# A change to a kernel

A Trainium2 kernel in Tile. Each change is traced through the code before it is run; then its result is given, and at the end why.

## The inputs

From the reference program:

~~~python
D_MODEL = 1024
BATCH = 1
SEQ = 512
DEPTH = 2
CHUNK = 64
D_MIX = D_MODEL
D_ATTN = D_MIX // 2
D_RG = D_MIX // 4
D_S5 = D_MIX - D_ATTN - D_RG
ATTN_HEAD_DIM = 64
ATTN_HEADS = D_ATTN // ATTN_HEAD_DIM
N_PREV_CHUNKS = 8
BAND = (N_PREV_CHUNKS + 1) * CHUNK
REL_CLIP = 128
RG_CONV_WIDTH = 4
RG_BLOCKS = 4
RG_BLOCK_DIM = D_RG // RG_BLOCKS
RG_C = 8.0
S5_GROUP_DIM = 16
S5_GROUPS = D_S5 // S5_GROUP_DIM
S5_STATE = 64
D_IN = 3 * D_ATTN + 2 * D_RG + D_S5
FFN_DIM = 2816
N_EXPERTS = 8
TOP_K = 2
EXPERT_DIM = 2816
EXPERT_BLOCK = 128
N_DENSE = (DEPTH + 1) // 2
N_MOE = DEPTH // 2
EPS = 1e-6
kernel_name = "hybrid_chunk_attn_rglru_s5_moe"
_first_inputs = setup_inputs
_narrow_inputs = setup_inputs
~~~

The reference program's inputs, by name, type and shape:

~~~text
x: float32 [1, 512, 1024]
norm_mix_g: float32 [2, 1024]
w_in: float32 [2, 1024, 2304]
attn_rel_bias: float32 [2, 8, 257]
rg_conv_w: float32 [2, 4, 256]
rg_conv_b: float32 [2, 256]
rg_wx: float32 [2, 4, 64, 64]
rg_bx: float32 [2, 256]
rg_wa: float32 [2, 4, 64, 64]
rg_ba: float32 [2, 256]
rg_lambda: float32 [2, 256]
s5_a_re: float32 [2, 16, 64]
s5_a_im: float32 [2, 16, 64]
s5_log_dt: float32 [2, 16]
s5_b_re: float32 [2, 16, 64, 16]
s5_b_im: float32 [2, 16, 64, 16]
s5_c_re: float32 [2, 16, 16, 64]
s5_c_im: float32 [2, 16, 16, 64]
s5_d: float32 [2, 256]
s5_w_glu: float32 [2, 256, 256]
g_group: float32 [2, 1024]
w_out: float32 [2, 1024, 1024]
norm_ffn_g: float32 [2, 1024]
ffn_w1: float32 [1, 1024, 2816]
ffn_w3: float32 [1, 1024, 2816]
ffn_w2: float32 [1, 2816, 1024]
moe_router: float32 [1, 1024, 8]
moe_w1: float32 [1, 8, 1024, 2816]
moe_w3: float32 [1, 8, 1024, 2816]
moe_w2: float32 [1, 8, 2816, 1024]
final_norm_g: float32 [1024]
~~~

## The kernel

This version passes the check below. Parts that the changes do not touch are left out, as marked.

~~~python
import math
from contextlib import ExitStack
import numpy as np
import concourse.bass as bass
import concourse.tile as tile
from concourse import mybir
from concourse.bass import ds
from concourse._compat import with_exitstack
F32 = mybir.dt.float32
F16 = mybir.dt.float16
I32 = mybir.dt.int32
U32 = mybir.dt.uint32
AF = mybir.ActivationFunctionType
OP = mybir.AluOpType
SP = mybir.EngineType.SP
S = 512
D = 1024
NB = S // 128
KD = D // 128
H = 8
FF = 2816
NF = FF // 128
NE = 8
NG = 16
WS = 1024.0
AS = 16.0
GS = 4.0
OUT_S = 1.0 / (WS * AS)
EPS = 1e-6
CAPS = [256, 240, 192, 176, 144, 128, 112, 80]
PAIRS = [(0, 7), (1, 6), (2, 5), (3, 4)]
BASE = [sum(CAPS[:i]) for i in range(NE)]
OVB = sum(CAPS)
def _max_overflow_blocks():
    best = {(0, S): 0}
    state = {(0, 2 * S, S): 0}
    for r in range(NE):
        nxt = {}
        for (_, left, top), nb in state.items():
            for blocks in range(0, (S + 127) // 128 + 1):
                c_min = 0 if blocks == 0 else CAPS[r] + 128 * (blocks - 1) + 1
                if c_min > min(left, top):
                    break
                key = (r + 1, left - c_min, top)
                nxt[key] = max(nxt.get(key, -1), nb + blocks)
        state = nxt
    return max(state.values())
AHEAD = 5
RAW_BUFS = 3
WS_BUFS = 7
T4_BUFS = 26
T2_BUFS = 12
MAXOV = _max_overflow_blocks()
ROWS = OVB + 128 * MAXOV
class Ctx:
    pass
@with_exitstack
def tile_trunk(ctx: ExitStack, tc: tile.TileContext, a: dict, out: bass.AP, dbg=None, upto=99):
    nc = tc.nc
    dbg = dbg or {}
    V, A, P, T, SY = nc.vector, nc.scalar, nc.gpsimd, nc.tensor, nc.sync
    cpool = ctx.enter_context(tc.tile_pool(name="cpool", bufs=1))
    t4p = ctx.enter_context(tc.tile_pool(name="t4p", bufs=T4_BUFS))
    t2p = ctx.enter_context(tc.tile_pool(name="t2p", bufs=T2_BUFS))
    smp = ctx.enter_context(tc.tile_pool(name="smp", bufs=4))
    rawp = ctx.enter_context(tc.tile_pool(name="rawp", bufs=RAW_BUFS))
    wsp = ctx.enter_context(tc.tile_pool(name="wsp", bufs=WS_BUFS))
    psp = ctx.enter_context(tc.tile_pool(name="psp", bufs=8, space=bass.MemoryType.PSUM))
    drp = ctx.enter_context(tc.tile_pool(name="drp", bufs=1, space=bass.MemoryType.DRAM))
    ctx.enter_context(tc.manual_schedule())
    def t4(shape, dt=F32, name="t"):
        return t4p.tile(shape, dt, tag="t4", name=name)
    def t2(shape, dt=F32, name="s"):
        return t2p.tile(shape, dt, tag="t2", name=name)
    def bank(shape=None, name="ps"):
        return psp.tile(shape or [128, 512], F32, tag="b", name=name)
    def sm(cols, dt=F32, name="sm", bufs=4, tag=None):
        return smp.tile([128, cols], dt, tag=tag or f"sm{name}{cols}", name=name, bufs=bufs)
    def dump(name, ap):
        if name in dbg:
            P.dma_start(dbg[name], ap)
    xt = [cpool.tile([128, D], F32, name=f"x{b}") for b in range(NB)]
    cst = cpool.tile([128, a["cst"].shape[1]], F32, name="cst")
    ident = cst[:, 0:128]
    triu = cst[:, 128:256]
    iota = cst[:, 256:512]
    ones = cst[:, 512:640]
    caps_r = cst[:, 640:648]
    base_r = cst[:, 648:656]
    s5p = cpool.tile([128, 3, 16], F32, name="s5p")
    rgp = cpool.tile([128, 2, 2, 8], F32, name="rgp")
    gcol = cpool.tile([128, 2, 2, 2], F32, name="gcol")
    pcn = cpool.tile([128, 3, 16], F32, name="pcn")
    for i, v in enumerate((-0.5, math.e, -1.0)):
        P.memset(pcn[:, i], v)
    gb = {}
    def load_gain(key, ap, q=A):
        gb[key] = t4([128, D], name=f"g{key}")
        q.dma_start(gb[key], bass.AP(tensor=ap.tensor, offset=ap.offset, ap=[[0, 128], [1, D]]))
    A.dma_start(s5p, a["s5p"])
    SY.dma_start(xt[0], a["x"][0:128, :])
    load_gain(("mix", 0), a["norm_mix_g"][0], SY)
    SY.dma_start(cst[:, 0:128], a["cst"][:, 0:128])
    SY.dma_start(xt[1], a["x"][128:256, :])
    def late_loads():
        A.dma_start(rgp, a["rgp"])
        A.dma_start(gcol, a["gcol"])
        A.dma_start(cst[:, 128:], a["cst"][:, 128:])
    chunks = []
    units = []
    W = Ctx()
    W.n_dma = W.n_split = W.pos = 0
    W.raw, W.left, W.done = {}, {}, {}
    def w_add(src, n, to=None):
        c = len(chunks)
        chunks.append((src, n))
        for o in range(0, n, 1024):
            units.append((c, o, min(1024, n - o), to))
    def w_pump(most=1 << 30):
        while W.n_dma < min(most, len(chunks)) and len(W.left) < RAW_BUFS:
            src, n = chunks[W.n_dma]
            t = rawp.tile([128, 2048], F32, tag="raw", name="raw")
            SY.dma_start(t[:, :n], src() if callable(src) else src)
            W.raw[W.n_dma] = t
            W.left[W.n_dma] = (n + 1023) // 1024
            W.n_dma += 1
    def w_split(dst=None):
        c, o, n, _ = units[W.n_split]
        r = W.raw[c][:, o:o + n]
        if dst is None:
            h = wsp.tile([128, 1024], F16, tag="wh", name="wh")
            lo = wsp.tile([128, 1024], F16, tag="wl", name="wl")
            W.done[W.n_split] = (h, lo)
            h, lo = h[:, :n], lo[:, :n]
        else:
            h, lo = dst
        A.activation(h, r, AF.Copy, scale=WS)
        V.scalar_tensor_tensor(lo, r, WS, h, op0=OP.mult, op1=OP.subtract)
        W.n_split += 1
        W.left[c] -= 1
        if W.left[c] == 0:
            del W.left[c], W.raw[c]
            w_pump()
    def w_ahead(n):
        while W.n_split < min(W.pos + n, len(units)) and units[W.n_split][3] is None:
            w_split()
    def w_get(ahead=AHEAD):
        w_ahead(ahead)
        r = W.done.pop(W.pos)
        W.pos += 1
        return r
    def w_to(dst):
        assert W.n_split == W.pos and units[W.n_split][3] is not None
        w_split(dst)
        W.pos += 1
    for l in range(2):
        for c in range(9):
            w_add(a["win"][l, c], 2048)
        for c in range(4):
            w_add(a["wout"][l, c], 2048, to="wo")
        if l == 0:
            for f in range(NF):
                w_add(a["fw13"][f], 2048)
            for c in range(KD):
                w_add(a["fw2"][c, :, 0:2048], 2048)
                w_add(a["fw2"][c, :, 2048:2816], 768)
    w_pump(1)
    for b in (2, 3):
        SY.dma_start(xt[b], a["x"][b * 128:(b + 1) * 128, :])
    w_pump()
    def rsqrt_col(ss, n, inv, tagn):
        v = sm(n, name="rv")
        P.tensor_scalar(v, ss, inv, EPS, op0=OP.mult, op1=OP.add)
        y = sm(n, name=f"rw{tagn}")
        P.tensor_tensor(y, v, pcn[:, 0, 0:n], op=OP.pow)
        return y
    def mul(o, x, y, e=None):
        (e or V).tensor_tensor(o, x, y, op=OP.mult)
    def add(o, x, y, e=None):
        (e or V).tensor_tensor(o, x, y, op=OP.add)
    def sub(o, x, y, e=None):
        (e or V).tensor_tensor(o, x, y, op=OP.subtract)
    tcount = [0]
    def tv(n, dt=F32):
        tcount[0] += 1
        return smp.tile([128, n], dt, tag=f"tv{n}_{dt}", name=f"tv{tcount[0]}", bufs=18)
    RND = 12582912.0
    def fma(o, x, c, y, n):
        t = tv(n)
        P.tensor_scalar(t, x, c, None, op0=OP.mult)
        add(o, t, y, P)
    def horner(x, coef, last, n):
        y = tv(n)
        P.tensor_scalar(y, x, coef[0], coef[1], op0=OP.mult, op1=OP.add)
        for c in coef[2:]:
            mul(y, y, x, P)
            P.tensor_scalar(y, y, c, None, op0=OP.add)
        if last is not None:
            mul(y, y, last, P)
        return y
    def vexp(o, x, n):
        P.tensor_tensor(o, pcn[:, 1, 0:n], x, op=OP.pow)
    def vrcp(o, x, n):
        P.tensor_tensor(o, x, pcn[:, 2, 0:n], op=OP.pow)
    def vround(k):
        P.tensor_scalar(k, k, RND, None, op0=OP.add)
        P.tensor_scalar(k, k, RND, None, op0=OP.subtract)
    def vsincos(so, co, y, n):
# ... lines 209 to 218 left out
        cf = ((0.0, -1 / 3628800.), (1 / 362880., 1 / 40320.), (-1 / 5040., -1 / 720.), (1 / 120., 1 / 24.),
              (-1 / 6., -0.5), (1.0, 1.0))
        sc = sm(2 * n, name="sc", bufs=1).rearrange("p (i n) -> p i n", i=2)
        cc = sm(2 * n, name="cc", bufs=1).rearrange("p (i n) -> p i n", i=2)
        for i in range(2):
            P.memset(sc[:, i], cf[0][i])
# ... lines 225 to 248 left out
    NP = 16
    are, aim, ldt = s5p[:, 0], s5p[:, 1], s5p[:, 2]
    pc = cpool.tile([128, 16, NP], F32, name="pc")
    dt_, ex, sn, cs, a_re, a_im, f_re, f_im, r8, c8, s8 = (pc[:, i] for i in range(11))
    sp4 = cpool.tile([128, 2, 2, 2], F32, name="sp4")
    rgh = cpool.tile([128, 2, 2, 2], F32, name="rgh")
# ... lines 255 to 277 left out
    def small_params2():
# ... lines 279 to 282 left out
        for i in range(3):
            c_, s_ = (c8, s8) if i == 2 else (tv(NP), tv(NP))
            t1 = tv(NP)
            mul(t1, s, s, P)
# ... lines 287 to 290 left out
    def rg_params():
# ... lines 292 to 294 left out
        P.tensor_scalar(lv.rearrange("p (l h) -> p l h", l=2), lam, -1.0, None, op0=OP.mult)
        P.tensor_scalar(z, lv, 0.0, None, op0=OP.max)
        P.tensor_scalar(ng, lv, 0.0, None, op0=OP.min)
        sub(ng, ng, z, P)
        vexp(z, ng, n)
# ... lines 300 to 304 left out
        p = horner(q2, [1 / 17., 1 / 15., 1 / 13., 1 / 11., 1 / 9., 1 / 7., 0.2, 1 / 3., 1.0], q, n)
        P.tensor_scalar(lv, lv, 0.0, None, op0=OP.max)
        fma(p, p, 2.0, lv, n)
        pv = p.rearrange("p (l h) -> p l h", l=2)
# ... lines 309 to 311 left out
    def cmul(o_re, o_im, x_re, x_im, y_re, y_im, tmp, e):
        t1, t2 = tmp
        mul(t1, x_re, y_re, e)
        mul(t2, x_im, y_im, e)
        sub(o_re, t1, t2, e)
        mul(t1, x_re, y_im, e)
        mul(t2, x_im, y_re, e)
        add(o_im, t1, t2, e)
    def s5_prep(l):
        Z = Ctx()
        j = slice(8 * l, 8 * l + 8)
        e = P
        def a0(e=P):
# ... lines 325 to 344 left out
            Z.nci = Z.bb[:, 2]
        big = lambda t: t.unsqueeze(2).to_broadcast([128, 8, 8, 16])
        pwb = lambda i, o: Z.pw[:, i, o:o + 8].rearrange("p k j -> p j k").unsqueeze(3).to_broadcast([128, 8, 8, 16])
        def a1(e=V):
            Z.wb = [t4([128, 8, 8, 16], name=f"wb{i}") for i in range(2)]
            tm = [t4([128, 8, 8, 16], name=f"wbt{i}") for i in range(2)]
            cmul(Z.wb[0], Z.wb[1], big(Z.bb[:, 0]), big(Z.bb[:, 1]), pwb(0, 0), pwb(1, 0), tm, e)
        def a2(e=P):
            Z.ca = [t4([128, 8, 8, 16], name=f"ca{i}") for i in range(2)]
            t1, t2_ = [t4([128, 8, 8, 16], name=f"cat{i}") for i in range(2)]
            cr, ci = Z.bc[:, :, 2], Z.nci
            mul(t1, big(cr), pwb(0, 1), e)
            mul(t2_, big(ci), pwb(1, 1), e)
            add(Z.ca[0], t1, t2_, e)
            mul(t1, big(ci), pwb(0, 1), e)
            mul(t2_, big(cr), pwb(1, 1), e)
            sub(Z.ca[1], t1, t2_, e)
        def a3(e=P):
# ... lines 363 to 365 left out
            E = Z.E
# ... lines 367 to 386 left out
        def a4():
            Z.wbT = [t4([128, 8, 128], name=f"wbT{i}") for i in range(2)]
            for i in range(2):
                for h in range(2):
                    ps = bank([128, 4, 128])
                    for q in range(4):
                        T.transpose(ps[:, q], Z.wb[i][:, 4 * h + q].rearrange("p s c -> p (s c)"), ident)
                    A.activation(Z.wbT[i][:, 4 * h:4 * h + 4], ps, AF.Copy)
            Z.wb = None
        def a5():
            Z.K = [t4([16, 8, 8, 16], name=f"K{i}") for i in range(2)]
            for q in range(2):
# ... lines 399 to 406 left out
                for par in range(2):
                    A.activation(Z.K[par][:, 4 * q:4 * q + 4], pss[par], AF.Copy)
            dd = t2([16, NG, 16], name="dd")
            A.dma_start(dd, a["s5d"][:, l])
# ... lines 411 to 414 left out
        def a6():
            Z.wt = [t4([128, 8, 128], name=f"wt{i}") for i in range(2)]
            for i in range(2):
                P.memset(Z.wt[i], 0.0)
        def a7():
            for i in range(2):
                for k in range(8):
                    A.dma_start(Z.wt[i][16 * k:16 * k + 16, :, 16 * (7 - k):128],
                                Z.K[i][:, :, 0:k + 1].rearrange("p g l c -> p g (l c)"))
            Z.K = None
        Z.steps = [a0, a1, a2, a3, a4, a5, a6, a7]
        return Z
    def mm3(ps, wh, wl, xh, xl, start, stop):
        T.matmul(ps, wh, xh, start=start, stop=False)
        T.matmul(ps, wh, xl, start=False, stop=False)
        T.matmul(ps, wl, xh, start=False, stop=stop)
    def mm3t(ps, xh, xl, wh, wl, start, stop):
        T.matmul(ps, xh, wh, start=start, stop=False)
        T.matmul(ps, xh, wl, start=False, stop=False)
        T.matmul(ps, xl, wh, start=False, stop=stop)
    def split_ps(h, lo, ps, scale):
        A.activation(h, ps, AF.Copy, scale=scale)
        V.scalar_tensor_tensor(lo, ps, scale, h, op0=OP.mult, op1=OP.subtract)
    def norm1(b, g):
        ss = sm(1, name="ss")
        u = t4([128, D], name="u")
        A.activation(u, xt[b], AF.Square, accum_out=ss)
        r = rsqrt_col(ss, 1, 1.0 / D, "n")
        V.scalar_tensor_tensor(u, xt[b], r, g, op0=OP.mult, op1=OP.mult)
        return u
    def norm2(b, u, uh, ul):
        for hf in range(2):
            ps = bank([128, 4, 128])
            for q in range(4):
                T.transpose(ps[:, q], u[:, (4 * hf + q) * 128:(4 * hf + q + 1) * 128], ident)
            split_ps(uh[hf][:, :, b * 128:(b + 1) * 128], ul[hf][:, :, b * 128:(b + 1) * 128], ps, AS)
    def alloc_u(name):
        return [t4([128, 4, 512], F16, name=f"{name}{i}") for i in range(2)]
    def mixer(l, Z, side, n1, n2):
        st = Ctx()
        uh, ul = alloc_u("uh"), alloc_u("ul")
        us_d = drp.tile([256, 8, 64], F32, name=f"usd{l}")
        ys_d = drp.tile([256, 8, 64], F32, name=f"ysd{l}")
        def load_small():
            st.rgw = t2([128, 2, 2, 128], name="rgw")
            A.dma_start(st.rgw, a["rgw"][l])
            st.wg = t2([128, 2, 256], name="wg")
            A.dma_start(st.wg, a["wglu"][l])
            st.ga = t2([128, 512], name="ga_")
            g = a["g_group"][l]
            A.dma_start(st.ga, bass.AP(tensor=g.tensor, offset=g.offset, ap=[[0, 128], [1, 512]]))
        def proj_v(b, ws):
            ps = bank()
            m = slice(b * 128, b * 128 + 128)
            for c, (wh, wl) in enumerate(ws):
                for k in range(KD):
                    w = slice(k * 128, k * 128 + 128)
                    mm3t(ps[:, c * 128:(c + 1) * 128], uh[k // 4][:, k % 4, m], ul[k // 4][:, k % 4, m], wh[:, w], wl[:, w],
                         k == 0, k == KD - 1)
            A.activation(st.v[b // 2][:, b % 2], ps, AF.Copy, scale=OUT_S)
        def proj(out, scale=OUT_S, rr=None):
            wh, wl = w_get()
            ps = bank()
            for k in range(KD):
                w = slice(k * 128, k * 128 + 128)
                mm3(ps, wh[:, w], wl[:, w], uh[k // 4][:, k % 4], ul[k // 4][:, k % 4], k == 0, k == KD - 1)
            A.activation(out, rr(ps) if rr else ps, AF.Copy, scale=scale)
        def rg_conv(i):
            if i == 0:
                st.xc = t4([128, 2, 512], name="xc")
            w = rgp[:, l, i]
            o = st.xc[:, i]
            x0 = st.xr[:, i]
            V.tensor_scalar(o, x0, w[:, 3:4], w[:, 4:5], op0=OP.mult, op1=OP.add)
            for k in (2, 1, 0):
                d = 3 - k
                V.scalar_tensor_tensor(o[:, d:512], x0[:, 0:512 - d], w[:, k:k + 1], o[:, d:512], op0=OP.mult, op1=OP.add)
        def rg_gates(gi):
            t = t4([128, 2, 512], name="tg")
            if gi:
                st.ta = t
            else:
                st.tx = t
            for i in range(2):
                ps = bank()
                T.matmul(ps, st.rgw[:, gi, i], st.xc[:, i], start=True, stop=True)
                A.activation(t[:, i], ps, AF.Tanh, scale=0.5, bias=rgh[:, l, i, gi:gi + 1])
        def rg_a():
            st.a = t4([128, 2, 512], name="ga")
            for i in range(2):
                A.activation(st.a[:, i], st.ta[:, i], AF.Exp, scale=sp4[:, l, i, 1:2], bias=sp4[:, l, i, 1:2])
            for i in range(2):
                A.activation(st.ta[:, i], st.ta[:, i], AF.Tanh, scale=sp4[:, l, i, 0:1], bias=sp4[:, l, i, 0:1])
            V.scalar_tensor_tensor(st.tx, st.tx, 1.0, st.xc, op0=OP.add, op1=OP.mult)
            mul(st.xc, st.a, st.a, P)
        def rg_b():
            V.scalar_tensor_tensor(st.ta, st.xc, 1.0, st.ta, op0=OP.add, op1=OP.mult)
            A.activation(st.ta, st.ta, AF.Sqrt)
            A.activation(st.gate, st.gate, AF.Gelu_apprx_tanh)
        def rg_scan():
            V.scalar_tensor_tensor(st.tx, st.tx, 0.5, st.ta, op0=OP.mult, op1=OP.mult)
            for i in range(2):
                V.tensor_tensor_scan(st.xc[:, i], st.a[:, i], st.tx[:, i], 0.0, op0=OP.mult, op1=OP.add)
            mul(st.gate, st.xc, st.gate, P)
            st.tx = st.a = st.ta = st.xc = None
        def fnorm(y, gi, k0, half):
            F = Ctx()
            def f1():
                F.sq = t4([128, 2, 512], name="sq")
                A.activation(F.sq, y(), AF.Square)
            def f2():
                ps = bank([128, 512])
                for b in range(NB):
                    for i in range(2):
                        T.matmul(ps[:, b:b + 1], F.sq[:, i, b * 128:(b + 1) * 128], ones[:, 0:1], start=(i == 0), stop=(i == 1))
                ss = sm(4, name="fss")
                V.tensor_copy(ss, ps[:, 0:4])
                r = rsqrt_col(ss, 4, half * half / 256.0, "f")
                F.r2 = sm(4, name="fr2")
                V.tensor_scalar(F.r2, r, half * AS, None, op0=OP.mult)
            def f3():
                pr = bank([128, 512])
                for b in range(NB):
                    T.matmul(pr[:, b * 128:(b + 1) * 128], F.r2[:, b:b + 1].to_broadcast([128, 128]), ident, start=True, stop=True)
                for i in range(2):
                    V.scalar_tensor_tensor(F.sq[:, i], y()[:, i], gcol[:, l, gi, i:i + 1], pr, op0=OP.mult, op1=OP.mult)
                A.activation(st.mh[1][:, k0:k0 + 2], F.sq, AF.Copy)
                sub(st.ml[1][:, k0:k0 + 2], F.sq, st.mh[1][:, k0:k0 + 2])
            return f1, f2, f3
        def s5_out():
            A.dma_start(us_d.rearrange("(h p) s c -> p h s c", h=2), st.us)
        def s5_in():
            st.U = t4([128, NG, 64], name="U")
            src = us_d.rearrange("(g ch) s c -> s ch g c", ch=16)
            for k in range(8):
                A.dma_start(st.U[16 * k:16 * k + 16], src[7 - k])
# ... lines 551 to 567 left out
        def s5_scan():
            rr = Z.R.rearrange("p j c -> p (j c)")
            tm = st.dm
            for i in range(2):
                V.tensor_tensor_scan(tm[i][:, 1].rearrange("p j c -> p (j c)"), rr,
                                     tm[i][:, 0].rearrange("p j c -> p (j c)"), 0.0, op0=OP.mult, op1=OP.add)
            st.sp = t4([128, 2, 8, 64], name="s5p_")
            P.memset(st.sp[:, :, :, 0:1], 0.0)
            er, ei = Z.E[:, 0, :, 0:63], Z.E[:, 1, :, 0:63]
            sr, si = tm[0][:, 1, :, 0:63], tm[1][:, 1, :, 0:63]
            cmul(st.sp[:, 0, :, 1:64], st.sp[:, 1, :, 1:64], sr, si, er, ei, (tm[0][:, 0, :, 0:63], tm[1][:, 0, :, 0:63]), P)
            st.dm = None
# ... lines 580 to 592 left out
        def s5_back1():
            dst = ys_d.rearrange("(g ch) s c -> s ch g c", ch=16)
            for s in range(8):
                A.dma_start(dst[s], st.ys[16 * s:16 * s + 16])
        def s5_back2():
            st.yT = t4([128, 2, 512], name="yT")
            A.dma_start(st.yT, ys_d.rearrange("(h p) s c -> p h (s c)", h=2))
        def s5_glu():
            st.y2 = t4([128, 2, 512], name="y2")
            for i in range(2):
                ps = bank()
                for k in range(2):
                    T.matmul(ps, st.wg[:, k, i * 128:(i + 1) * 128], st.yT[:, k], start=(k == 0), stop=(k == 1))
                tg = t2([128, 512], name="tg")
                A.activation(tg, ps, AF.Tanh, scale=0.5)
                yv = st.y2[:, i].rearrange("p (c s) -> p s c", s=8)
                V.scalar_tensor_tensor(yv, tg.rearrange("p (s c) -> p s c", s=8), 1.0,
                                       st.yT[:, i].rearrange("p (s c) -> p s c", s=8), op0=OP.add, op1=OP.mult)
            st.yT = None
        AT, bias, osb = {}, {}, {}
        def load_bias(hp):
            t = t4([128, 2, 512], name="bias")
            A.dma_start(t, a["bias"][l, hp])
            P.memset(t[0:64, :, 448:512], -1e30)
            bias[hp] = t
        def att_s(u):
            hp, qb = divmod(u, 4)
            n = 128 * (qb + 1)
            mx, nm, sl = sm(2, name="mx"), sm(2, name="nm"), sm(2, name="sl", bufs=8)
            sc = t4([128, 2, 512], name="sc")
            for s in range(2):
# ... lines 624 to 626 left out
                V.tensor_tensor_reduce(sc[:, s, :n], ps[:, :n], bias[hp][:, s, 512 - n:512], 1.0, -3.0e38,
                                       op0=OP.add, op1=OP.max, accum_out=mx[:, s:s + 1])
            V.tensor_scalar(nm, mx, -1.0, None, op0=OP.mult)
            for s in range(2):
                A.activation(sc[:, s, :n], sc[:, s, :n], AF.Exp, bias=nm[:, s:s + 1], accum_out=sl[:, s:s + 1])
            AT[u] = (sc, sl)
        def att_t(u):
# ... lines 634 to 637 left out
            for s in range(2):
# ... lines 639 to 641 left out
                if s == 0:
                    A.activation(pT[:, s, :n], ps[:, :n], AF.Copy)
                else:
                    V.tensor_copy(pT[:, s, :n], ps[:, :n])
            V.reciprocal(sl, sl)
            AT[u] = (pT, sl)
        def att_pv(u):
            hp, qb = divmod(u, 4)
            pT, sl = AT.pop(u)
            if hp == 0:
                osb[qb] = t2([128, 512], name="osb")
# ... lines 653 to 658 left out
            mul(osb[qb][:, hp * 128:(hp + 1) * 128].rearrange("p (s d) -> p s d", s=2), po,
                sl.unsqueeze(2).to_broadcast([128, 2, 64]))
        def att_o1(qb):
            ss = sm(1, name="ss")
            o = t2([128, 512], name="o")
            A.activation(o, osb[qb], AF.Square, accum_out=ss)
            r = rsqrt_col(ss, 1, 1.0 / 512, "n")
            V.scalar_tensor_tensor(o, osb[qb], r, st.ga, op0=OP.mult, op1=OP.mult)
            osb[qb] = o
        def att_o2(qb):
            if qb == 0:
                st.mh[0] = t4([128, 4, 512], F16, name="mh0")
                st.ml[0] = t4([128, 4, 512], F16, name="ml0")
            ps = bank([128, 4, 128])
            o = osb.pop(qb)
            for q in range(4):
                T.transpose(ps[:, q], o[:, q * 128:(q + 1) * 128], ident)
            split_ps(st.mh[0][:, :, qb * 128:(qb + 1) * 128], st.ml[0][:, :, qb * 128:(qb + 1) * 128], ps, AS)
        wo = []
        def load_wo():
            t = t4([128, 2, D], F16, name="wo")
            w_to((t[:, 0], t[:, 1]))
            wo.append(t)
        def w_out(b, hf):
            ps = bank()
            c = slice(hf * 512, hf * 512 + 512)
            m = slice(b * 128, b * 128 + 128)
            for k in range(KD):
                kk = (k + 4) % 8
                mm3t(ps, st.mh[kk // 4][:, kk % 4, m], st.ml[kk // 4][:, kk % 4, m], wo[kk][:, 0, c], wo[kk][:, 1, c],
                     k == 0, k == KD - 1)
            V.scalar_tensor_tensor(xt[b][:, c], ps, OUT_S, xt[b][:, c], op0=OP.mult, op1=OP.add)
        def run(key):
            for f in side.pop(key, []):
                f()
        st.v = [t4([128, 2, 512], name=f"v{i}") for i in range(2)]
        g = gb["mix", l]
        u = {0: norm1(0, g)}
        w_ahead(4)
        u[1] = norm1(1, g)
        norm2(0, u.pop(0), uh, ul)
        ws = [w_get(4 - c) for c in range(4)]
        run("start")
        load_small()
        for b in range(NB):
            if b + 2 < NB:
                u[b + 2] = norm1(b + 2, g)
            if b + 1 < NB:
                norm2(b + 1, u.pop(b + 1), uh, ul)
            if b == NB - 1:
                w_ahead(2)
            proj_v(b, ws)
            run(("v", b))
        ws = None
        st.us = t4([128, 2, 8, 64], name="us")
        for i in range(2):
            proj(st.us[:, i].rearrange("p s c -> p c s"), rr=lambda ps: ps.rearrange("p (c s) -> p c s", s=8))
        run("us")
        st.xr = t4([128, 2, 512], name="xr")
        proj(st.xr[:, 0])
        s5_out()
        proj(st.xr[:, 1])
        run("xr")
        st.gate = t4([128, 2, 512], name="gate")
        rg_conv(0)
        proj(st.gate[:, 0])
        rg_conv(1)
        st.xr = None
        s5_in()
        proj(st.gate[:, 1])
        run("gate")
        rg_gates(1)
        st.q, st.k = [None, None], [None, None]
        def qk(i, isk):
            o = st.k if isk else st.q
            if i % 2 == 0:
                o[i // 2] = t4([128, 2, 512], name="k" if isk else "q")
            proj(o[i // 2][:, i % 2], OUT_S if isk else OUT_S * 0.125)
        qk(0, 0)
        rg_gates(0)
        load_bias(0)
        qk(0, 1)
        run("k0")
        rg_a()
        st.mh = [None, t4([128, 4, 512], F16, name="mh1")]
        st.ml = [None, t4([128, 4, 512], F16, name="ml1")]
        f1, f2, f3 = fnorm(lambda: st.gate, 0, 0, 1.0)
        e1, e2, e3 = fnorm(lambda: st.y2, 1, 2, 0.5)
        q = lambda i: qk(i, 0)
        k = lambda i: qk(i, 1)
        pre = {0: [lambda: q(1), rg_b], 1: [lambda: k(1), rg_scan], 4: [lambda: q(2)], 5: [lambda: k(2)],
               8: [lambda: q(3)], 9: [lambda: k(3)]}
        post = {1: [s5_state], 2: [f1, s5_scan], 3: [f2], 4: [f3, s5_y], 5: [s5_back1],
                6: [s5_back2], 8: [s5_glu], 9: [e1], 10: [e2], 11: [e3, load_wo, load_wo],
                12: [load_wo, load_wo, lambda: att_o1(0)],
                13: [load_wo, load_wo, lambda: att_o1(1), lambda: att_o2(0)],
                14: [load_wo, load_wo, lambda: att_o1(2), lambda: w_out(0, 0)],
                15: [lambda: att_o1(3), lambda: att_o2(1), lambda: w_out(0, 1), lambda: att_o2(2), lambda: w_out(1, 0), lambda: att_o2(3)]}
        if l == 0:
            late = {2: [s5_state], 3: [f1, s5_scan], 4: [f2], 5: [f3, s5_y], 6: [s5_back1], 7: [s5_back2],
                    9: [s5_glu], 10: [e1], 11: [e2, load_wo, load_wo]}
            post[1] = []
            post.update(late)
            post[12] = [e3] + post[12]
            post[8] = []
        att_s(0)
        att_s(1)
        for u_ in range(16):
            if u_ + 2 < 16:
                att_s(u_ + 2)
            if u_ == 0:
                att_t(0)
            for f in pre.get(u_, []):
                f()
            if u_ + 1 < 16:
                att_t(u_ + 1)
            att_pv(u_)
            for f in post.get(u_, []):
                f()
            run(u_)
            if u_ in (0, 4, 8):
                load_bias(u_ // 4 + 1)
        u[0] = n1(0)
        w_out(1, 1)
        n2(0, u.pop(0))
        w_out(2, 0)
        u[1] = n1(1)
        w_out(2, 1)
        n2(1, u.pop(1))
        w_out(3, 0)
        u[2] = n1(2)
        w_ahead(AHEAD)
        w_out(3, 1)
        n2(2, u.pop(2))
        u[3] = n1(3)
        return u
    hh = {}
    def make_norm(key, l, tok=None):
        def n1(b):
            u = norm1(b, gb[key, l])
            if tok is not None:
                t = t4([128, 2, D], F16, name="tok")
                tok.append(t)
                A.activation(t[:, 0], u, AF.Copy, scale=AS)
                V.scalar_tensor_tensor(t[:, 1], u, AS, t[:, 0], op0=OP.mult, op1=OP.subtract)
            return u
        def n2(b, u):
            if b == 0:
                hh["h"], hh["l"] = alloc_u("fh"), alloc_u("fl")
            norm2(b, u, hh["h"], hh["l"])
        return n1, n2
    Z0 = s5_prep(0)
    n1, n2 = make_norm("ffn", 0)
    z = Z0.steps
    side = {"start": [late_loads], ("v", 1): [small_params, z[0], z[3], z[2], rg_params], "xr": [z[1]], "k0": [z[4]],
            0: [z[5], z[6]], 1: [z[7]], 9: [lambda: load_gain(("ffn", 0), a["norm_ffn_g"][0])]}
    u = mixer(0, Z0, side, n1, n2)
    Z0 = None
    for b in range(NB):
        dump(f"xm0_{b}", xt[b])
    if upto < 1:
        return
    y_d = drp.tile([ROWS, D], F32, name="y_d")
    zt = t4([128, D], name="zt")
    P.memset(zt, 0.0)
    for i in range(MAXOV):
        P.dma_start(y_d[OVB + 128 * i:OVB + 128 * i + 128], zt)
    Z1 = s5_prep(1)
    z1 = dict(zip((2, 3, 5, 7, 11, 13, 15, 17), Z1.steps))
    def ffn_dense():
        gh, gl = [], []
        def evac(f, pp):
            if f % 4 == 0:
                gh.append(t4([128, 4, 512], F16, name="gh"))
                gl.append(t4([128, 4, 512], F16, name="gl"))
            sl = t2([128, 512], name="slu")
            A.activation(sl, pp[0], AF.Silu, scale=OUT_S)
            V.scalar_tensor_tensor(sl, pp[1], OUT_S * GS, sl, op0=OP.mult, op1=OP.mult)
            A.activation(gh[-1][:, f % 4], sl, AF.Copy)
            sub(gl[-1][:, f % 4], sl, gh[-1][:, f % 4])
        def half(ps, ws, c):
            wh, wl = ws
            for k in range(KD):
                w = slice(k * 128, k * 128 + 128)
                mm3(ps[:, c], wh[:, w], wl[:, w], hh["h"][k // 4][:, k % 4, c], hh["l"][k // 4][:, k % 4, c], k == 0, k == KD - 1)
        lo, hi, al = slice(0, 384), slice(384, 512), slice(0, 512)
        for f in range(NF):
            pp = [bank(), bank()]
            if f == 0:
                ws = [w_get(), w_get()]
                for m in range(2):
                    half(pp[m], ws[m], lo)
                n2(3, u.pop(3))
                for m in range(2):
                    half(pp[m], ws[m], hi)
            else:
                for m in range(2):
                    half(pp[m], w_get(), al)
            evac(f, pp)
            if f in z1:
                z1[f]()
        hh["h"] = hh["l"] = None
        sc = 1.0 / (GS * WS)
        for dt in range(KD):
            ws = [w_get(AHEAD if dt < 6 else 3) for _ in range(3)]
            ps = bank([128, NB, 128])
            for b in range(NB):
                m = slice(b * 128, b * 128 + 128)
                for f in range(NF):
                    wh, wl = ws[f // 8]
                    c = slice((f % 8) * 128, (f % 8) * 128 + 128)
                    mm3t(ps[:, b], gh[f // 4][:, f % 4, m], gl[f // 4][:, f % 4, m], wh[:, c], wl[:, c], f == 0, f == NF - 1)
            c = slice(dt * 128, dt * 128 + 128)
            for b in range(NB):
                V.scalar_tensor_tensor(xt[b][:, c], ps[:, b], sc, xt[b][:, c], op0=OP.mult, op1=OP.add)
            if dt == 4:
                load_gain(("mix", 1), a["norm_mix_g"][1])
    ffn_dense()
    for b in range(NB):
# ... lines 878 to 880 left out
    tok = []
    n1, n2 = make_norm("ffn", 1, tok)
    side = {9: [lambda: load_gain(("ffn", 1), a["norm_ffn_g"][1])]}
    u = mixer(1, Z1, side, n1, n2)
    Z1 = None
    n2(3, u.pop(3))
    for b in range(NB):
        dump(f"xm1_{b}", xt[b])
    if upto < 3:
        return
    rt = cpool.tile([128, KD, NE], F32, name="rt")
    P.dma_start(rt, a["router"])
    rth = cpool.tile([128, 2, KD, NE], F16, name="rth")
    A.activation(rth[:, 0], rt, AF.Copy, scale=WS)
    V.scalar_tensor_tensor(rth[:, 1], rt, WS, rth[:, 0], op0=OP.mult, op1=OP.subtract)
    tri16 = cpool.tile([128, 2, 128], F16, name="tri16")
    V.tensor_copy(tri16[:, 0], triu)
    V.tensor_copy(tri16[:, 1], ones)
    def rtile(name, shape, dt=F32):
        return cpool.tile([128] + shape, dt, name=name)
# ... lines 901 to 911 left out
    for b in range(NB):
        V.max(mx[:, b], lg[:, b])
        V.max_index(ix[:, b], mx[:, b], lg[:, b])
    ixf = rtile("ixf", [2, NB])
# ... lines 916 to 924 left out
    for k in range(2):
        V.tensor_tensor(oh[:, k], i8.unsqueeze(1).to_broadcast([128, NB, NE]),
                        ixf[:, k].unsqueeze(2).to_broadcast([128, NB, NE]), op=OP.is_equal)
    m16 = rtile("m16", [NB, NE], F16)
    add(m16, oh[:, 0], oh[:, 1])
    psr = bank([128, NB + 1, NE])
# ... lines 931 to 934 left out
    for b in range(NB):
        T.matmul(psr[:, NB], tri16[:, 1], m16[:, b], start=(b == 0), stop=(b == NB - 1))
    pos = rtile("pos", [NB + 1, NE])
    V.tensor_copy(pos, psr)
    cnt = pos[:, NB]
    cso = rtile("cso", [8])
    cix = rtile("cix", [8], U32)
    V.max(cso, cnt)
    V.max_index(cix, cso, cnt)
    _, es = nc.values_load_multi_w_load_instructions(cix.bitcast(I32)[0:1, 0:NE], engines=[SP], min_val=0, max_val=NE - 1)
    def ld13(r, f):
        w_add(lambda: a["mw13"][ds(es[r], 1), f].rearrange("a p c -> p (a c)"), 2048)
    def ld2(r, c):
        for o, n in ((0, 2048), (2048, 768)):
            w_add(lambda o=o, n=n: a["mw2"][ds(es[r], 1), c, :, o:o + n].rearrange("a p c -> p (a c)"), n)
    for pair in PAIRS:
        for f in range(NF):
# ... lines 952 to 975 left out
    sub(dl, dl, tq)
    bc = lambda t: t.unsqueeze(1).to_broadcast([128, NB, NE])
    sl = rtile("sl", [NB, NE])
    V.tensor_tensor(sl, pos[:, 0:NB], bc(ecap), op=OP.is_ge)
    mul(sl, sl, bc(dl))
    add(sl, sl, pos[:, 0:NB])
    add(sl, sl, bc(ebase))
    slot = rtile("slot", [2, NB])
    for k in range(2):
        mul(oh[:, k], oh[:, k], sl)
    V.tensor_reduce(slot, oh, axis=mybir.AxisListType.X, op=OP.add)
# ... lines 987 to 991 left out
    ib = iota[:, 0:MAXOV].unsqueeze(2).to_broadcast([128, MAXOV, NE])
    bo = lambda t: t.unsqueeze(1).to_broadcast([128, MAXOV, NE])
    V.tensor_tensor(ob[:, 0], ib, bo(ost), op=OP.is_ge)
    V.tensor_tensor(ob[:, 1], ib, bo(cum), op=OP.is_lt)
# ... lines 996 to 1002 left out
    class Expert:
        def __init__(self, N, rows):
            self.N, self.rows = N, rows
            self.nblk = (N + 127) // 128
            self.small = N <= 128
        def hilo(self, name, tiles):
            r = []
            for i in range(tiles):
                if self.small:
                    t = t4([128, 2, 8, 128], F16, name=name)
                    r.append((t[:, 0, :, :self.N], t[:, 1, :, :self.N]))
                else:
                    r.append(tuple(t4([128, 8, 256], F16, name=name)[:, :, :self.N] for _ in range(2)))
            return r
        def onehot(self, rel):
            N = self.N
            self.ohs = t2([128, NB, 256], F16, name="ohs")
            tmp = t2([128, NB, 256], F16, name="oht")
            for b in range(NB):
                V.tensor_scalar(tmp[:, b, :N], iota[:, :N], rel[:, 0, b:b + 1], None, op0=OP.is_equal)
                V.scalar_tensor_tensor(self.ohs[:, b, :N], iota[:, :N], rel[:, 1, b:b + 1], tmp[:, b, :N],
                                       op0=OP.is_equal, op1=OP.add)
        def gather(self, d):
            N = self.N
            if d == 0:
                self.xg = self.hilo("xg", 1)[0]
            ps = bank([128, 2, 256])
            for i in range(2):
                for b in range(NB):
                    T.matmul(ps[:, i, :N], tok[b][:, i, d * 128:(d + 1) * 128], self.ohs[:, b, :N], start=(b == 0), stop=(b == NB - 1))
            A.activation(self.xg[0][:, d], ps[:, 0, :N], AF.Copy)
            V.tensor_copy(self.xg[1][:, d], ps[:, 1, :N])
            if d == KD - 1:
                self.ohs = None
        def up(self, f, get):
            N = self.N
# ... lines 1039 to 1043 left out
            for m in range(2):
                wh, wl = get()
                for k in range(KD):
                    w = slice(k * 128, k * 128 + 128)
                    mm3(ps[:, m, :N], wh[:, w], wl[:, w], self.xg[0][:, k], self.xg[1][:, k], k == 0, k == KD - 1)
            sg = t2([128, 2, 256], name="sg")
            gh, gl = self.g[f // 8]
            A.activation(sg[:, 0, :N], ps[:, 0, :N], AF.Silu, scale=OUT_S)
            V.scalar_tensor_tensor(sg[:, 1, :N], ps[:, 1, :N], OUT_S * GS, sg[:, 0, :N], op0=OP.mult, op1=OP.mult)
            A.activation(gh[:, f % 8], sg[:, 1, :N], AF.Copy)
            sub(gl[:, f % 8], sg[:, 1, :N], gh[:, f % 8])
            if f == NF - 1:
                self.xg = None
        def down(self, dt, get):
            N = self.N
            ps = bank()
            for f in range(NF):
                if f % 8 == 0:
                    wh, wl = get()
                c = slice((f % 8) * 128, (f % 8) * 128 + 128)
                gh, gl = self.g[f // 8]
                mm3(ps[:, :N], wh[:, c], wl[:, c], gh[:, f % 8], gl[:, f % 8], f == 0, f == NF - 1)
            self.yt = t2([128, 256], name="yt")
            A.activation(self.yt[:, :N], ps[:, :N], AF.Copy, scale=1.0 / (GS * WS))
            if dt == KD - 1:
                self.g = None
        def back(self, dt):
# ... lines 1071 to 1074 left out
            for i in range(self.nblk):
                n = min(128, self.N - 128 * i)
                T.transpose(self.pst[i][:n, (dt % 4) * 128:(dt % 4) * 128 + 128], self.yt[:, i * 128:i * 128 + n], ident)
                if dt % 4 == 3:
# ... lines 1079 to 1083 left out
    def rel_slots(off):
        rel = sm(2 * NB, name="rel").rearrange("p (k b) -> p k b", k=2)
        if isinstance(off, float):
            V.tensor_scalar(rel, slot, -off, None, op0=OP.add)
        else:
            V.tensor_scalar(rel, slot, off, None, op0=OP.subtract)
        return rel
    ex = [Expert(CAPS[r], lambda i, n, r=r: y_d[BASE[r] + 128 * i:BASE[r] + 128 * i + n]) for r in range(NE)]
    def prep(pair, d):
        for r in pair:
            if d == 0:
                ex[r].onehot(rel_slots(float(BASE[r])))
            ex[r].gather(d)
    for d in range(KD):
        prep(PAIRS[0], d)
    for p, pair in enumerate(PAIRS):
        for f in range(NF):
            for r in pair:
                ex[r].up(f, w_get)
        last = None
        for dt in range(KD):
            for r in pair:
                ex[r].down(dt, w_get)
                if last is not None:
                    ex[last[0]].back(last[1])
                last = (r, dt)
            if p + 1 < len(PAIRS):
                prep(PAIRS[p + 1], dt)
        ex[last[0]].back(last[1])
    nov = nc.values_load(obe[0:1, MAXOV:MAXOV + 1], min_val=0, max_val=MAXOV)
    with tc.For_i(0, nov, 1) as it:
        e = nc.values_load(obe[0:1, ds(it, 1)], engines=[SP], min_val=0, max_val=NE - 1)
        x = Expert(128, lambda i, n: y_d[ds(it * 128 + OVB, 128)])
        x.onehot(rel_slots(ctr))
        for d in range(KD):
            x.gather(d)
        jobs = [(lambda f=f: a["mw13"][ds(e, 1), f], 2048) for f in range(NF)]
        for c in range(KD):
            jobs += [(lambda c=c: a["mw2"][ds(e, 1), c, :, 0:2048], 2048), (lambda c=c: a["mw2"][ds(e, 1), c, :, 2048:2816], 768)]
        todo = []
        def get():
            if not todo:
                src, n = jobs.pop(0)
                r = rawp.tile([128, 2048], F32, tag="raw", name="raw")
                SY.dma_start(r[:, :n], src().rearrange("a p c -> p (a c)"))
                for o in range(0, n, 1024):
                    m = min(1024, n - o)
                    h = wsp.tile([128, 1024], F16, tag="wh", name="wh")
                    lo = wsp.tile([128, 1024], F16, tag="wl", name="wl")
                    A.activation(h[:, :m], r[:, o:o + m], AF.Copy, scale=WS)
                    V.scalar_tensor_tensor(lo[:, :m], r[:, o:o + m], WS, h[:, :m], op0=OP.mult, op1=OP.subtract)
                    todo.append((h, lo))
            return todo.pop(0)
        for f in range(NF):
            x.up(f, get)
        for dt in range(KD):
            x.down(dt, get)
            x.back(dt)
        V.tensor_scalar(ctr, ctr, 128.0, None, op0=OP.add)
    load_gain("fin", a["final_norm_g"])
    for b in range(NB):
        for k in range(2):
            yg = t4([128, D], name="yg")
            P.indirect_dma_start(out=yg, out_offset=None, in_=y_d[:, :],
                                 in_offset=bass.IndirectOffsetOnAxis(ap=sloti[:, k, b:b + 1], axis=0))
            V.scalar_tensor_tensor(xt[b], yg, gt[:, k, b:b + 1], xt[b], op0=OP.mult, op1=OP.add)
        dump(f"xf1_{b}", xt[b])
        ss = sm(1, name="ss")
        o = t4([128, D], name="of")
        A.activation(o, xt[b], AF.Square, accum_out=ss)
        r = rsqrt_col(ss, 1, 1.0 / D, "n")
        V.scalar_tensor_tensor(o, xt[b], r, gb["fin"], op0=OP.mult, op1=OP.mult)
        SY.dma_start(out[b * 128:(b + 1) * 128], o)
def _skew_index():
    i = np.arange(128)[:, None]
    j = np.arange(512)[None, :]
    return np.clip(i + 384 - j, -128, 128) + 128
def pack(inputs):
    f = {k: np.asarray(v) for k, v in inputs.items()}
    c = np.ascontiguousarray
    o = {}
    o["x"] = c(f["x"].reshape(S, D))
    w = f["w_in"]
    qk = [w[:, :, o + 128 * i:o + 128 * i + 128] for i in range(4) for o in (0, 512)]
    w = np.concatenate([w[:, :, 1024:1536], w[:, :, 2048:2304], w[:, :, 1536:2048]] + qk, axis=2)
    o["win"] = c(w.reshape(2, 8, 128, 9, 2, 128).transpose(0, 3, 2, 4, 1, 5)).reshape(2, 9, 128, 2048)
    o["wout"] = c(f["w_out"].reshape(2, 4, 2, 128, 1024).transpose(0, 1, 3, 2, 4)).reshape(2, 4, 128, 2048)
    def w13(w1, w3):
        n = w1.shape[0]
        t = np.stack([w1.reshape(n, 8, 128, NF, 128), w3.reshape(n, 8, 128, NF, 128)], axis=1)
        return c(t.transpose(0, 4, 3, 1, 2, 5)).reshape(n, NF, 128, 2048)
    def w2(w_):
        n = w_.shape[0]
        return c(w_.reshape(n, NF, 128, 8, 128).transpose(0, 3, 2, 1, 4)).reshape(n, 8, 128, FF)
# ... lines 1178 to 1181 left out
    o["router"] = c(f["moe_router"][0].reshape(8, 128, 8).transpose(1, 0, 2))
    for k in ("norm_mix_g", "norm_ffn_g", "g_group", "final_norm_g"):
        o[k] = c(f[k])
    o["gcol"] = c(f["g_group"][:, 512:].reshape(2, 2, 2, 128).transpose(3, 0, 1, 2))
    bias = f["attn_rel_bias"][:, :, _skew_index()]
    o["bias"] = c(bias.reshape(2, 4, 2, 128, 512).transpose(0, 1, 3, 2, 4))
    hp = lambda t: t.reshape(2, 2, 128).transpose(2, 0, 1)
    cw = f["rg_conv_w"].reshape(2, 4, 2, 128).transpose(3, 0, 2, 1)
    o["rgp"] = c(np.concatenate([cw] + [hp(f[k])[..., None] for k in ("rg_conv_b", "rg_bx", "rg_ba", "rg_lambda")], axis=3))
# ... lines 1191 to 1197 left out
    o["s5p"] = c(sp.reshape(3, 2, 8, 2, 64).transpose(3, 4, 0, 1, 2)).reshape(128, 3, 16)
    cr = lambda t: t.transpose(0, 1, 3, 2)
    bc = np.stack([f["s5_b_re"], f["s5_b_im"], cr(f["s5_c_re"]), cr(f["s5_c_im"])])
    o["s5bc"] = c(bc.reshape(4, 2, 8, 2, 64, 16).transpose(1, 3, 4, 2, 0, 5)).reshape(2, 128, 8, 4, 16)
# ... lines 1202 to 1212 left out
def kernel(**inputs):
    import concourse.bacc as _bacc
    from concourse.bass_utils import run_bass_kernel_spmd as _run
    arrays = pack(inputs)
    nc = _bacc.Bacc("TRN2", target_bir_lowering=False, num_devices=1)
    aps = {k: nc.dram_tensor(k, v.shape, mybir.dt.from_np(v.dtype), kind="ExternalInput").ap() for k, v in arrays.items()}
    out = nc.dram_tensor("out", (S, D), F32, kind="ExternalOutput").ap()
    with tile.TileContext(nc) as tc:
        tile_trunk(tc, aps, out)
    r = _run(nc, [arrays], core_ids=[0])
    return r.results[0]["out"].reshape(1, S, D)
~~~

## The check

Each version is built for the chip and then run in the instruction-level simulator with its race detector on. The run must end, and the outputs must be finite and agree with the reference within bounds. A version can fail by a data race, a semaphore race, a deadlock, NaN or inf, wrong values, a read of memory that it has not written, or a refusal by the build. The simulator fills memory that was never written with NaN and refuses most reads of bytes that still belong to an earlier tile. Tile gives a tile its slot at its first write; tiles of one tag take their slots in the order in which the code first writes them, while other ready work may be reordered; a deadlock over slots is found when the kernel is built.

## Change 1, to the kernel above

~~~diff
--- before.py
+++ after.py
@@ -45,11 +45,13 @@
                 nxt[key] = max(nxt.get(key, -1), nb + blocks)
         state = nxt
     return max(state.values())
-AHEAD = 5
-RAW_BUFS = 3
-WS_BUFS = 7
-T4_BUFS = 26
-T2_BUFS = 12
+AHEAD = 4
+HI_AHEAD = 6
+RAW_BUFS = 4
+WH_BUFS = 8
+WL_BUFS = 6
+T4_BUFS = 25
+T2_BUFS = 10
 MAXOV = _max_overflow_blocks()
 ROWS = OVB + 128 * MAXOV
 class Ctx:
@@ -64,7 +66,7 @@
     t2p = ctx.enter_context(tc.tile_pool(name="t2p", bufs=T2_BUFS))
     smp = ctx.enter_context(tc.tile_pool(name="smp", bufs=4))
     rawp = ctx.enter_context(tc.tile_pool(name="rawp", bufs=RAW_BUFS))
-    wsp = ctx.enter_context(tc.tile_pool(name="wsp", bufs=WS_BUFS))
+    wsp = ctx.enter_context(tc.tile_pool(name="wsp", bufs=1))
     psp = ctx.enter_context(tc.tile_pool(name="psp", bufs=8, space=bass.MemoryType.PSUM))
     drp = ctx.enter_context(tc.tile_pool(name="drp", bufs=1, space=bass.MemoryType.DRAM))
     ctx.enter_context(tc.manual_schedule())
@@ -109,8 +111,8 @@
     chunks = []
     units = []
     W = Ctx()
-    W.n_dma = W.n_split = W.pos = 0
-    W.raw, W.left, W.done = {}, {}, {}
+    W.n_dma = W.n_hi = W.n_lo = W.pos = 0
+    W.raw, W.left, W.done, W.hi = {}, {}, {}, {}
     def w_add(src, n, to=None):
         c = len(chunks)
         chunks.append((src, n))
@@ -124,34 +126,49 @@
             W.raw[W.n_dma] = t
             W.left[W.n_dma] = (n + 1023) // 1024
             W.n_dma += 1
-    def w_split(dst=None):
-        c, o, n, _ = units[W.n_split]
+    def w_hi():
+        c, o, n, to = units[W.n_hi]
+        h = None
+        if to is None:
+            h = wsp.tile([128, 1024], F16, tag="wh", name="wh", bufs=WH_BUFS)
+            A.activation(h[:, :n], W.raw[c][:, o:o + n], AF.Copy, scale=WS)
+        W.hi[W.n_hi] = h
+        W.n_hi += 1
+    def w_lo(dst=None):
+        if W.n_hi == W.n_lo:
+            w_hi()
+        c, o, n, _ = units[W.n_lo]
         r = W.raw[c][:, o:o + n]
+        h = W.hi.pop(W.n_lo)
         if dst is None:
-            h = wsp.tile([128, 1024], F16, tag="wh", name="wh")
-            lo = wsp.tile([128, 1024], F16, tag="wl", name="wl")
-            W.done[W.n_split] = (h, lo)
+            lo = wsp.tile([128, 1024], F16, tag="wl", name="wl", bufs=WL_BUFS)
+            W.done[W.n_lo] = (h, lo)
             h, lo = h[:, :n], lo[:, :n]
         else:
             h, lo = dst
-        A.activation(h, r, AF.Copy, scale=WS)
+            A.activation(h, r, AF.Copy, scale=WS)
         V.scalar_tensor_tensor(lo, r, WS, h, op0=OP.mult, op1=OP.subtract)
-        W.n_split += 1
+        W.n_lo += 1
         W.left[c] -= 1
         if W.left[c] == 0:
             del W.left[c], W.raw[c]
             w_pump()
-    def w_ahead(n):
-        while W.n_split < min(W.pos + n, len(units)) and units[W.n_split][3] is None:
-            w_split()
-    def w_get(ahead=AHEAD):
-        w_ahead(ahead)
+    def w_ahead(n, nh=None):
+        nh = n if nh is None else nh
+        while W.n_lo < min(W.pos + n, len(units)) and units[W.n_lo][3] is None:
+            w_lo()
+        while W.n_hi < min(W.pos + nh, len(units)) and units[W.n_hi][0] in W.raw:
+            if units[W.n_hi][3] is None and W.n_hi - W.pos >= WH_BUFS - 1:
+                break
+            w_hi()
+    def w_get(ahead=AHEAD, hi=HI_AHEAD):
+        w_ahead(ahead, max(ahead, hi))
         r = W.done.pop(W.pos)
         W.pos += 1
         return r
     def w_to(dst):
-        assert W.n_split == W.pos and units[W.n_split][3] is not None
-        w_split(dst)
+        assert W.n_lo == W.pos and units[W.n_lo][3] is not None
+        w_lo(dst)
         W.pos += 1
     for l in range(2):
         for c in range(9):
@@ -697,7 +714,7 @@
         w_ahead(4)
         u[1] = norm1(1, g)
         norm2(0, u.pop(0), uh, ul)
-        ws = [w_get(4 - c) for c in range(4)]
+        ws = [w_get(4 - c, 0) for c in range(4)]
         run("start")
         load_small()
         for b in range(NB):
@@ -776,7 +793,7 @@
             for f in post.get(u_, []):
                 f()
             run(u_)
-            if u_ in (0, 4, 8):
+            if u_ in (1, 4, 8):
                 load_bias(u_ // 4 + 1)
         u[0] = n1(0)
         w_out(1, 1)
@@ -811,7 +828,7 @@
     n1, n2 = make_norm("ffn", 0)
     z = Z0.steps
     side = {"start": [late_loads], ("v", 1): [small_params, z[0], z[3], z[2], rg_params], "xr": [z[1]], "k0": [z[4]],
-            0: [z[5], z[6]], 1: [z[7]], 9: [lambda: load_gain(("ffn", 0), a["norm_ffn_g"][0])]}
+            1: [z[5], z[6]], 2: [z[7]], 9: [lambda: load_gain(("ffn", 0), a["norm_ffn_g"][0])]}
     u = mixer(0, Z0, side, n1, n2)
     Z0 = None
     for b in range(NB):
@@ -1128,8 +1145,8 @@
                 SY.dma_start(r[:, :n], src().rearrange("a p c -> p (a c)"))
                 for o in range(0, n, 1024):
                     m = min(1024, n - o)
-                    h = wsp.tile([128, 1024], F16, tag="wh", name="wh")
-                    lo = wsp.tile([128, 1024], F16, tag="wl", name="wl")
+                    h = wsp.tile([128, 1024], F16, tag="wh", name="wh", bufs=WH_BUFS)
+                    lo = wsp.tile([128, 1024], F16, tag="wl", name="wl", bufs=WL_BUFS)
                     A.activation(h[:, :m], r[:, o:o + m], AF.Copy, scale=WS)
                     V.scalar_tensor_tensor(lo[:, :m], r[:, o:o + m], WS, h[:, :m], op0=OP.mult, op1=OP.subtract)
                     todo.append((h, lo))
~~~

### Trace

1. The hunks, in the diff's order.
- Constants: `AHEAD` 5→4, new `HI_AHEAD = 6`, `RAW_BUFS` 3→4, `WH_BUFS` 8 and `WL_BUFS` 6 replace 7 and 7, `T4_BUFS` 26→25, `T2_BUFS` 12→10.
- Pool `wsp` gets a default of 1; tags `wh` and `wl` carry their own `bufs`.
- `w_split` becomes `w_hi` (ScalarE half) and `w_lo` (VectorE half), with counters `n_hi`, `n_lo` and dict `W.hi`. `w_ahead`, `w_get`, `w_to` follow.
- The first four gets of a mixer pass `hi=0`.
- `load_bias(1)` moves from the end of trip 0 to trip 1.
- In layer 0, `z[5], z[6]` move to trip 1 and `z[7]` to trip 2.
- The overflow loop names `bufs` for `wh` and `wl`.
No PSUM tag or bank count changes.

2. Space. `raw` adds one [128, 2048] F32 slot, 8192 bytes. `wh` plus `wl` is (8+6)·2048 = 28672, before 7·2·2048 = 28672. `t4` loses 4096. `t2` slots are at least 2048 bytes (`ohs` is 4·256·2), so two fewer return at least 4096. Net growth is zero or less.

3. Does every `wl` have its `wh`? `w_lo` begins `if W.n_hi == W.n_lo: w_hi()`, so `n_hi > n_lo` before `W.hi.pop(W.n_lo)`. First trip: `w_ahead(4)` makes lo 0..3, each preceded by its hi. A chunk is deleted only when its last lo is written, and `n_hi >= n_lo`; the hi loop tests `units[W.n_hi][0] in W.raw`. No high half reads an absent chunk. `h[:, :n]` in `w_hi` and `h[:, :n]` in `w_lo` agree, also for n = 768.

4. Could a `to` unit get a wrong high half? Units 18..25 are the first `wout`. At the last q/k get, pos is 17; the lo loop stops at 18, since its `to` is set. The hi loop may reach 23, storing `None` without a tile. `load_wo` calls `w_to`: the assertion sees n_lo = pos = 18, `W.hi.pop` gives `None`, and the else branch writes `h` through `A.activation(h, r, AF.Copy, scale=WS)` before the subtraction. At 23, n_hi equals n_lo and `w_hi` adds the missing `None`. After 25, both counters are 26.

5. Do `wh` and `wl` fit?
- Start: `ws` holds 0..3; `w_ahead(2)` at b = 3 brings 4, 5. That is 6 of each.
- Dense down, first get at p: lo p..p+3, hi p..p+5.
- Third get: pos = p+2, lo p..p+5 is 6, exactly `WL_BUFS`; hi p..p+7 is 8, exactly `WH_BUFS`. The next list starts after the last matmul of the old one in written order.
- dt = 7 uses ahead 3: lo ends at q+2, hi at q+5. Mixer 1 then has `w_ahead(4)`, and later q..q+5, 6 of each.
- Experts consume one unit before the next get: at most 4 lo and 6 hi, plus nothing held.
Both tags sit at their limit but not over it.

6. Raw slots. `w_pump` requires `len(W.left) < RAW_BUFS`, and an entry leaves `W.left` after its last `V.scalar_tensor_tensor` is written. So the fifth DMA reuses a slot whose readers are already written. Both readers, ScalarE and VectorE, are tracked by Tile, which orders the overwrite. The queue on SP waits only on earlier work. The pump after expert chunks are added is in lines left out.

7. Is any bias read before its load? `1 // 4 + 1` is 1, so trip 1 loads bias 1; its first reader is `att_s(4)` in trip 2. Bias 0's last reader is `att_s(3)` in trip 1, before the new load. Trips 4 and 8 load 2 and 3 for trips 6 and 10. Closed by `run(u_)` followed by `load_bias(u_ // 4 + 1)`.

8. The moved S5 steps. `a5` makes `K`, `a6` clears `wt`, `a7` copies K into `wt` in trip 2 after `post[2]`, which holds `s5_state`. The expected reader of `wt`, `s5_y`, is in `post[5]`. Bodies of `s5_state` and `s5_y` are left out; printed names give `s5_state` no need of `wt`, but that is not proven.

9. Do 25 `t4` slots hold in layer 0? At `att_s(3)` the printed tiles are uh/ul 4, v 2, q/k 2, bias 0, gate, U, rg 4, wbT 2, ca 2: 18 plus... recount in the next step.

10. Sum: 4+2+2+1+1+1+4+2+2 = 19. The earlier version adds K 2, wt 2, bias 1, and up to three score tiles: 27 against 26. Since that version builds, one counted tile must not take a t4 slot or must end sooner; `att_t`'s allocation of `pT` is left out and is the likely place. The new order has five fewer there: 22 by the same count. At the end of trip 1, rg's four are gone: 15 + 4 + two score tiles = 21, with bias 1 replacing bias 0. In trip 2, `s5_state` adds the two `dm` tiles while K still lives: about 23, plus E if it is t4. K then leaves.

11. Layer 1 has wt already built: base 21. `att_s(2)` makes 24, and `att_t(0)` would make 25 if `pT` takes a t4 slot. Bias 1 is no longer there in trip 1, so `att_s(3)` also stays at 24. The allocation of E is left out; as a further t4 tile it would bring 26. The same counting already overstates layer 0, so it proves no overflow.

12. Other t4 peaks. Dense up at f = 17: gh/gl 10, fh/fl 4, ca 2, wbT 2, K 2, wt 2 = 22, plus possibly E. Mixer 1's tail: wo 8, mh/ml 4, fh/fl 4, tok 3, gain 1, u 1 = 21. Experts 3 and 4: tok 4, xg 4, g 12 = 20. All under 25.

13. `t2` at 10. Attention holds wg, ga and four osb: 6, with `tg` or `o` beside them. At trip 1 osb has 2, with wg, ga and `dd`: 5. Experts hold two `ohs`, one `tmp`, a `yt` or `sg`. Temporaries of `s5_state` and the small S5 tables are left out; with wg, ga and four osb held, the printed tiles leave two to four slots.

14. Weighing. The printed arithmetic is unchanged, each split pair keeps its order of writes, and space is neutral. The riskiest access is the eighth live `wh` at the third down get, closed by `W.n_hi - W.pos >= WH_BUFS - 1` and `max(ahead, hi)` being 6. The remaining danger is a slot deadlock in `t4` or `t2` through unseen tiles; the moved K, wt and bias 1 lower the layer 0 peak that the lost slot needs. The forecast is that it builds and agrees.

Verdict before the run: it passes the check (chance of passing: 66 in 100).

### Result

The version passed the check.

## Why change 1 passed

A near version deadlocked:

~~~text
DeadlockException: Deadlock detected!
Tile wh_177 (needed by I-178, InstActivation from kernel.py::134) is waiting for a slot of tag 'wh' (without tag= or offset=, a tile's tag is its name) of pool 'wsp' (bufs=8); all of that tag's slots are held by wh_127, wh_131, wh_137, wh_141, wh_169, wh_171, wh_173, wh_175.
Tile raw_810 (needed by I-811, InstDMACopy from kernel.py::125) is waiting for a slot of tag 'raw' (without tag= or offset=, a tile's tag is its name) of pool 'rawp' (bufs=4); all of that tag's slots are held by raw_104, raw_106, raw_135, raw_145.
If the tiles on a line above must be live at the same time, raise bufs= for their tag or give some of them another tag.
[cut]
~~~

From that version to this one:

~~~diff
--- before.py
+++ after.py
@@ -51,6 +51,6 @@
 WH_BUFS = 8
 WL_BUFS = 6
-T4_BUFS = 24
-T2_BUFS = 12
+T4_BUFS = 25
+T2_BUFS = 10
 MAXOV = _max_overflow_blocks()
 ROWS = OVB + 128 * MAXOV
@@ -715,5 +715,5 @@
         u[1] = norm1(1, g)
         norm2(0, u.pop(0), uh, ul)
-        ws = [w_get(4 - c) for c in range(4)]
+        ws = [w_get(4 - c, 0) for c in range(4)]
         run("start")
         load_small()
@@ -794,5 +794,5 @@
                 f()
             run(u_)
-            if u_ in (0, 4, 8):
+            if u_ in (1, 4, 8):
                 load_bias(u_ // 4 + 1)
         u[0] = n1(0)
@@ -829,5 +829,5 @@
     z = Z0.steps
     side = {"start": [late_loads], ("v", 1): [small_params, z[0], z[3], z[2], rg_params], "xr": [z[1]], "k0": [z[4]],
-            0: [z[5], z[6]], 1: [z[7]], 9: [lambda: load_gain(("ffn", 0), a["norm_ffn_g"][0])]}
+            1: [z[5], z[6]], 2: [z[7]], 9: [lambda: load_gain(("ffn", 0), a["norm_ffn_g"][0])]}
     u = mixer(0, Z0, side, n1, n2)
     Z0 = None
~~~

The easiest place to break is the start of a mixer, where `ws` keeps units 0 to 3 through all four `proj_v` calls. `w_ahead(4)` first makes four `wh` tiles. With `w_get(4 - c, 0)`, `max(ahead, hi)` is 4, 3, 2, 1, so no further high half is made. At the last block `w_ahead(2)` adds units 4 and 5: six `wh` against 8, six `wl` against 6.

The near version used `w_get(4 - c)`, hence hi = 6. The four gets reach units 5, 6, 7 and 8: a ninth `wh` while units 0 to 3 are still held. The message shows exactly this: four early holders (wh_127 to wh_141), four later (wh_169 to wh_175), and wh_177 waiting. Its write is an ACTIVATE placed before the later ScalarE work that `proj_v` of the remaining blocks depends on, so `ws` is never released. The wait for raw_810 is likely a consequence: its slots match chunks 2 to 5, and chunk 2 is freed only by later low halves.

The deciding rule, from the message and the code: live tiles of a tag may not exceed its `bufs` when the release lies behind the waiting write. `W.n_hi - W.pos` does not count units already taken. The near version with only this line altered: not run.

On a chip. No chip run of this version is shown, and a pass in the simulator leaves that open.

The trace in hindsight. Step 5 decided it: its start count, "That is 6 of each", is right, but it never says that `hi=0` produces it, nor counts the nine without it.

Step 14: "closed by `W.n_hi - W.pos >= WH_BUFS - 1`" is false. No call passes more than 6, so inside the loop the difference is at most 5 and the break at 7 never fires; the cap of 6 does the work.

Step 5: "lo ends at q+2, hi at q+5" is one too high if q is mixer 1's first unit, as in its "q..q+5": q+1 and q+4.

Step 10: "one counted tile must not take a t4 slot or must end sooner" does not follow; a tile may wait for a slot without a cycle.

Steps 8 to 13 rest partly on left-out lines; the pass settles their `t4` and `t2` slot doubts.

To carry over. When a prefetch depth grows separately from its consumer, count the tiles that the consumer has already taken and still holds, not only those ahead of the read position, at each place that gathers several before using them.
